# A change to a kernel

A Trainium2 kernel in Tile. Each change is traced through the code before it is run; then its result is given, and at the end why.

## The inputs

From the reference program:

~~~python
D_MODEL = 1024
BATCH = 1
SEQ = 512
DEPTH = 2
GRID_W = 64
CTX_LEN = 256
N_MIXERS = 2
N_MOD = 9
D_FF = 2816
GMLP_D_FF = 6 * D_MODEL
GMLP_HALF = GMLP_D_FF // 2
CHUNK = 128
GMLP_GROUPS = 8
HEAD_DIM = 128
N_HEADS = D_MODEL // HEAD_DIM
N_KV_HEADS = 2
Q_DIM = N_HEADS * HEAD_DIM
KV_DIM = N_KV_HEADS * HEAD_DIM
ROPE_THETA = 10000.0
Q_BLOCK = 128
LN_EPS = 1e-5
RMS_EPS = 1e-6
ALPHA = (2.0 * DEPTH) ** 0.25
BETA = (8.0 * DEPTH) ** -0.25
N_A = (DEPTH + 1) // 2
N_B = DEPTH // 2
kernel_name = "hybrid_gmlp_gqa_macaron_deepnorm_dit"
_drawn_inputs = setup_inputs
def setup_inputs(seed: int = 0) -> dict:
    key = jax.random.key(seed)
    ks = jax.random.split(key, 20)
    f32 = jnp.float32
    nrm = lambda k, shape, s: jax.random.normal(k, shape, f32) * s
    return {
        "x": nrm(ks[0], (BATCH, SEQ, D_MODEL), 1.0),
        "c": nrm(ks[1], (BATCH, D_MODEL), 1.0),
        "ctx": nrm(ks[2], (BATCH, CTX_LEN, D_MODEL), 1.0),
        "c_ctx": nrm(ks[3], (D_MODEL,), 1.0),
        "w_mod": nrm(ks[4], (DEPTH, D_MODEL, N_MOD * D_MODEL), D_MODEL ** -0.5),
        "b_mod": nrm(ks[5], (DEPTH, N_MOD * D_MODEL), 0.02),
        "ln_g": 1.0 + nrm(ks[6], (DEPTH, 3, D_MODEL), 0.02),
        "ln_b": nrm(ks[7], (DEPTH, 3, D_MODEL), 0.02),
        "ffn_w_in": nrm(ks[8], (DEPTH, 2, D_MODEL, 2 * D_FF), D_MODEL ** -0.5),
        "ffn_w_out": nrm(ks[9], (DEPTH, 2, D_FF, D_MODEL), BETA * D_FF ** -0.5),
        "gmlp_w_in": nrm(ks[10], (N_A, D_MODEL, GMLP_D_FF), D_MODEL ** -0.5),
        "gmlp_ln_g": 1.0 + nrm(ks[11], (N_A, GMLP_HALF), 0.02),
        "gmlp_ln_b": nrm(ks[12], (N_A, GMLP_HALF), 0.02),
        "gmlp_w_s": nrm(ks[13], (N_A, GMLP_GROUPS, CHUNK, CHUNK), CHUNK ** -0.5),
        "gmlp_b_s": 1.0 + nrm(ks[14], (N_A, GMLP_GROUPS, CHUNK), 0.02),
        "gmlp_w_out": nrm(ks[15], (N_A, GMLP_HALF, D_MODEL), BETA * GMLP_HALF ** -0.5),
        "attn_w_qkv": nrm(ks[16], (N_B, D_MODEL, Q_DIM + 2 * KV_DIM), D_MODEL ** -0.5),
        "attn_q_norm": 1.0 + nrm(ks[17], (N_B, HEAD_DIM), 0.02),
        "attn_k_norm": 1.0 + nrm(ks[18], (N_B, HEAD_DIM), 0.02),
        "attn_w_o": nrm(ks[19], (N_B, Q_DIM, D_MODEL), BETA * Q_DIM ** -0.5),
    }
def setup_inputs(seed=0):
    import zlib
    import numpy as np
    out = dict(_drawn_inputs(seed))
    spreads = {}
    factors = {'ctx': 6.167,
     'b_mod': 3.42,
     'gmlp_ln_g': 8.0,
     'gmlp_ln_b': 8.0,
     'gmlp_b_s': 8.0,
     'attn_q_norm': 8.0,
     'attn_k_norm': 8.0}
    for name, (base, spread) in spreads.items():
        noise = np.random.default_rng([zlib.crc32(name.encode()), seed]).standard_normal(out[name].shape)
        drawn = base * np.exp(spread * noise) if base else spread * noise
        out[name] = __import__('jax').numpy.asarray(drawn.astype(out[name].dtype))
    for name, factor in factors.items():
        out[name] = (out[name] * factor).astype(out[name].dtype)
    return out
~~~

## The kernel

This version passes the check below. Parts that the changes do not touch are left out, as marked.

~~~python
from contextlib import ExitStack, contextmanager, nullcontext
import concourse.bass as bass
import concourse.tile as tile
from concourse import bass_isa, mybir
from concourse.masks import make_identity
F32 = mybir.dt.float32
F32R = mybir.dt.float32r
AF = mybir.ActivationFunctionType
ALU = mybir.AluOpType
AX = mybir.AxisListType
P = 128
D = 1024
KD = D // P
LAT = 512
CTX = 256
NB_LAT = LAT // P
NB_CTX = CTX // P
NB = NB_LAT + NB_CTX
TOK = LAT + CTX
# ... lines 20 to 22 left out
GMLP_HALF = 3072
GMLP_CH = GMLP_HALF // P
GMLP_GROUPS = 8
HEAD_DIM = 128
N_HEADS = 8
N_KV = 2
GRID_W = 64
ALPHA = (2.0 * DEPTH) ** 0.25
LN_EPS = 1e-5
Z_EPS = LN_EPS / ALPHA**2
RMS_EPS = 1e-6
FF = D_FF // P
W_BUFS = 8
RAW_BUFS = 6
MRAW_BUFS = 3
ZRAW_BUFS = 3
READ_LATER, TURN_LATER = 4, 7
FIRST_OPEN = [(2, 0), (3, 0), (4, 0)]
SECOND_OPEN = [(2, 1), (0, 0), (3, 1), (1, 0), (4, 1), (0, 1), (5, 0), (1, 1), (5, 1)]
OPEN = [(0, 0), (1, 0), (0, 1), (2, 0), (1, 1), (3, 0), (2, 1), (4, 0), (3, 1), (5, 0), (4, 1), (5, 1)]
OPENED = 6
# ... lines 44 to 50 stand in the diff
    [(0, 2), (0, 3), (0, 4)],
    [(0, 5), (0, 6), (0, 7), (0, 8), (1, 0), (1, 1)],
    [(1, 5), (1, 2), (1, 3)],
    [(1, 6), (1, 4), (1, 7)],
    [],
    [(1, 8)],
]
class Pinned:
# ... lines 59 to 65 left out
class Backbone:
    def __init__(self, tc, io):
        self.tc, self.nc, self.io = tc, tc.nc, io
        nc = tc.nc
        self.pe, self.dve, self.act = Pinned(tc, nc.tensor), nc.vector, nc.scalar
        self.sp, self.pool = Pinned(tc, nc.sync), Pinned(tc, nc.gpsimd)
    def run(self):
        tc = self.tc
        with (
            tc.tile_pool(name="const", bufs=1) as self.const,
            tc.tile_pool(name="main", bufs=1) as self.main,
            tc.tile_pool(name="small", bufs=2) as self.small,
            tc.tile_pool(name="dram", bufs=1, space=bass.MemoryType.DRAM) as self.dram,
        ):
            with ExitStack() as self.psum_stack:
                self.psum_layout(0)
                self.body()
    def psum_layout(self, pairs):
        self.psum_stack.close()
# ... lines 85 to 87 left out
        return self.psum.tile([P, 512], F32, tag="ps", name="ps")
# ... lines 89 to 94 left out
    def sm(self, shape, name, bufs=4, dt=F32):
        if shape == [P]:
            name, bufs = "s512", 3
        return self.small.tile([P, *shape], dt, tag=name, name=name, bufs=bufs)
    def mm(self, out, lhsT, rhs, start, stop, **kw):
        self.pe.matmul(out, lhsT, rhs, start=start, stop=stop, **kw)
    def tp(self, out, in_):
        n = in_.shape[0]
        self.pe.transpose(out, in_, self.ident[0:n, 0:n])
    def split(self, hi, lo, src):
        i = self.act.copy(hi, src)
        self.dve.tensor_tensor(lo, src, hi.bitcast(F32), ALU.subtract)
        return i.ins
    def split_later(self, hi, lo, src, key=None):
        self.act.copy(hi, src)
        self.lows.append((key, lambda: self.dve.tensor_tensor(lo, src, hi.bitcast(F32), ALU.subtract)))
    def flush(self):
        lows, self.lows = self.lows, []
        for _, f in lows:
            f()
    def slot(self, post, n=1, fills=0):
# ... lines 116 to 126 stand in the diff
        if mul is None:
            self.dve.tensor_scalar(ve, var, eps, None, ALU.add)
        else:
            self.dve.tensor_scalar(ve, var, mul, eps, ALU.mult, ALU.add)
        self.last_rstd = self.nc.gpsimd.tensor_tensor(rs, ve, self.mhalf[:, 0:1].to_broadcast([P, n]), ALU.pow).ins
        return rs
    def weight_order(self):
        io = self.io
        jobs = []
        def ffn(l, s, strassen=True, kernel_start=False):
            wi = io["ffn_w_in"][l, s].rearrange("(k p) f -> p k f", p=P)
            wo = io["ffn_w_out"][l, s]
            def cut(o, f, half):
                return wi[:, 4 * half : 4 * half + 4, o + f * P : o + f * P + P]
            start = FIRST_OPEN + SECOND_OPEN if kernel_start else OPEN
            if strassen:
                jobs.append(("u", [cut(0, f, half) for f, half in start]))
            for f in range(FF):
                if strassen:
                    srcs = [cut(0, f, 0), cut(D_FF, f, 0), cut(D_FF, f, 1), cut(0, f, 1)]
                    jobs.append(("r" if f < OPENED else "s", srcs))
                else:
                    jobs.append(("u", [cut(o, f, half) for o in (0, D_FF) for half in range(2)]))
            if strassen:
                through(wo, FF)
            else:
                order = Acts.orders(FF, KEPT_LAT, READ_BACK_LAT)[0]
                out(wo, order[:-CLOSE_LAT], 1)
                out(wo, order[-CLOSE_LAT:], CLOSE_LAT)
        def piece(wo, f, half):
            return wo[f * P : f * P + P, half * 512 : half * 512 + 512]
        def out(wo, order, n):
            for x in range(0, len(order), n):
                jobs.append(("u", [piece(wo, f, half) for half in range(2) for f in order[x : x + n]]))
        def through(wo, n):
            for half, order in enumerate(Acts.orders(n, KEPT, READ_BACK)):
                jobs.append(("u", [piece(wo, f, half) for f in order]))
        wm = io["w_mod"][0].rearrange("(k p) f -> p k f", p=P)
        quarter = lambda q: [
            wm[:, 2 * j : 2 * j + 2, i * D + q * 256 : i * D + q * 256 + 256] for i in (1, 0) for j in range(4)
        ]
        ffn(0, 0, True, True)
        first = jobs.pop(0)[1]
# ... lines 170 to 177 left out
        for j in range(GMLP_CH):
            jobs.append(("u", us(j)))
        through(io["gmlp_w_out"][0], GMLP_CH)
# ... lines 181 to 191 left out
    def load_raw(self):
        while self.raw_live < RAW_BUFS and self.wsrc:
            src = self.wsrc.pop(0)
            raw = self.main.tile([P, 512], F32, tag="raw", bufs=RAW_BUFS, name="raw")
# ... lines 196 to 213 left out
    def units(self, jobs):
        dve = self.dve
        for kind, srcs in jobs:
# ... lines 217 to 227 left out
            dve.tensor_tensor(s1, u1, u2, ALU.add)
            dve.tensor_tensor(s2, s1, g1, ALU.subtract)
            yield self.unit_of(s2)
            dve.tensor_tensor(u1, g1, u1, ALU.subtract)
# ... lines 232 to 241 left out
            dve.tensor_tensor(s2, g2, s2, ALU.subtract)
# ... lines 243 to 245 left out
    def pump(self, most=9):
        while self.wlive + self.reserve < W_BUFS and most:
            w = next(self.unit, None)
            if w is None:
                return
            self.wready.append(w)
            self.wlive += 1
            most -= 1
    def weights(self, n):
        while len(self.wready) < n:
            assert self.wlive + self.reserve < W_BUFS
            self.pump(1)
        out, self.wready = self.wready[:n], self.wready[n:]
        if any(key is w for key, _ in self.lows for w in out):
            self.flush()
        return out
    def release(self, n):
        self.wlive -= n
    def filler_raw(self):
        while len(self.mraw) < MRAW_BUFS and self.mseq:
            raw = self.main.tile([P, 512], F32, tag="mraw", bufs=MRAW_BUFS, name="mraw")
            self.sp.dma_start(raw, self.mseq.pop(0))
            self.mraw.append(raw)
    def next_raw(self):
        self.filler_raw()
        return self.mraw.pop(0)
    def zplace(self):
        return self.main.tile([P, 512], F32, tag="zraw", bufs=ZRAW_BUFS, name="zraw")
    def acc(self):
        return self.main.tile([P, 512], F32, tag="acc", bufs=4, name="acc")
    def mod_unit(self, l, i):
        nc, io = self.nc, self.io
# ... lines 278 to 284 stand in the diff
                raw, dve = self.next_raw(), self.dve
                for c in range(nconds):
                    cs = self.cs[:, c * KD + k : c * KD + k + 1]
                    if k:
                        dve.scalar_tensor_tensor(accs[c], raw, cs, accs[c], ALU.mult, ALU.add)
                    else:
                        dve.tensor_scalar(accs[c], raw, cs, None, ALU.mult)
# ... lines 292 to 294 left out
            s = slice(half * 512, half * 512 + 512)
            for c in range(nconds):
                nc.gpsimd.partition_all_reduce(accs[c], accs[c], P, bass_isa.ReduceOp.add)
                nc.gpsimd.dma_start(m[c : c + 1, s], accs[c][0:1, :], accum_op=ALU.add)
            yield
        self.mod_sent.add((l, i))
        if i % 3 == 2:
            self.mod_done.add((l, i))
        elif {(l, i - i % 3), (l, i - i % 3 + 1)} <= self.mod_sent:
            self.later(READ_LATER, lambda: self.mod_columns(l, i - i % 3))
    def nconds(self, l, i):
        return 2 if (l, i) < (1, 5) else 1
    def mod_columns(self, l, i):
# ... lines 308 to 315 left out
        self.later(TURN_LATER - READ_LATER, finish)
    def later(self, n, f):
        self.pending.append([n, f])
    def residual(self, prev, nblocks):
        for b in range(nblocks):
            self.sp.dma_start(self.z[b], self.zsrc[b])
        if prev is None:
            return
        for half in range(2):
            s = slice(half * 512, half * 512 + 512)
            rows = []
            for name in ("ln_g", "ln_b"):
                row = self.zplace()
                src = self.io[name][prev[0], prev[1], s].unsqueeze(0)
                self.sp.dma_start(row, src.to_broadcast([P, 512]))
                rows.append(row)
            for _ in range(2 if half else 4):
                yield
            for b in range(nblocks):
                z = self.z[b][:, s]
                self.dve.tensor_tensor(z, z, rows[0], ALU.mult)
                self.dve.tensor_tensor(z, z, rows[1], ALU.add)
                yield
    def residual_begin(self, prev, nblocks):
        self.zsum = [self.dram.tile([P, D], F32, name=f"zsum{b}") for b in range(nblocks)]
# ... lines 341 to 347 stand in the diff
            self.sp.dma_start(gain, src.unsqueeze(0).to_broadcast([P, 512]))
        self.zseq = [(b, half) for half in range(2) for b in range(nblocks)]
        self.zraw = []
        self.z_raw()
    def z_raw(self):
        while len(self.zraw) < ZRAW_BUFS - 1 and self.zseq:
            b, half = self.zseq.pop(0)
            raw = self.zplace()
            self.sp.dma_start(raw, self.zsrc[b][:, half * 512 : half * 512 + 512])
            self.zraw.append((b, half, raw))
    def residual_step(self):
        if self.zraw:
            b, half, raw = self.zraw.pop(0)
            self.z_raw()
            self.dve.tensor_tensor(raw, raw, self.zgain[half], ALU.mult)
            self.add_to_z(b, half, raw)
    def add_to_z(self, b, half, src):
        s = slice(half * 512, half * 512 + 512)
        op = ALU.add if (b, half) in self.z_begun else ALU.bypass
        self.z_begun.add((b, half))
        self.nc.gpsimd.dma_start(self.zsum[b][:, s], src, accum_op=op)
    def begin_sublayer(self, n):
        mods = [self.mod_unit(*m) for m in MOD_PLAN[n]]
        self.mseq += [
            self.io["w_mod"][l, k * P : k * P + P, i * D + half * 512 : i * D + half * 512 + 512]
# ... lines 373 to 379 left out
    def fill(self, n=1):
        for _ in range(n):
            with self.behind():
                for x in self.pending:
                    x[0] -= 1
                due = [x for x in self.pending if x[0] < 0]
                self.pending = [x for x in self.pending if x[0] >= 0]
                for _, f in due:
                    f()
                next(self.filler, None)
    @contextmanager
    def behind(self):
        with ExitStack() as stack:
            for i in (self.last_rstd, self.last_low):
                if i is not None:
                    stack.enter_context(self.tc.issue_after(i))
            yield
    def need(self, *units):
        for u in units:
            while u not in self.mod_done:
                self.fill()
    def load_gate(self, l, i, nblocks):
        self.need((l, i))
        gate = self.main.tile([P, 2, D], F32, tag="gate", bufs=1, name="gate")
        for c in range(2 if nblocks > NB_LAT else 1):
            self.sp.dma_start(gate[:, c], self.mods[l, i][c : c + 1, :].to_broadcast([P, D]))
        self.gate = gate
    def mod_vectors(self, l, i, nconds, prev):
# ... lines 408 to 411 left out
        scale = self.modT[l][:, 0:nconds, (i + 1) * KD : (i + 2) * KD]
# ... lines 413 to 444 left out
        ps = self.bank()
# ... lines 446 to 461 left out
        for b, half, ps, on_dve in parts:
# ... lines 463 to 476 left out
        banks = [self.h_transposes(b, half) for half in range(2)]
        for low in self.h_modulate((b, 0, banks[0], False), (b, 1, banks[1], True)):
            self.last_low = low().ins
    def combine(self):
        sub = lambda out, a, b: self.dve.tensor_tensor(out, a, b, ALU.subtract)
        cut = lambda t: t[:, :].rearrange("p (k t) -> p k t", t=P)
# ... lines 483 to 546 left out
    def norm_stats(self, st):
        mv = self.sm([2], "mv")
        self.dve.bn_aggr(mv, st)
        return mv, self.rstd(mv[:, 1:2], 1, eps=Z_EPS)
    def norm_bias(self, mv, rs):
        nb = self.sm([1], "nb")
        self.dve.scalar_tensor_tensor(nb, mv[:, 0:1], -1.0, rs, ALU.mult, ALU.mult)
        return nb
    def products(self, ps, b, acts, ws, first=True, last=True):
        n = len(acts)
        for f in range(n):
            ahi, alo = acts[f](b)
            w = ws[f]
            self.mm(ps, ahi, w[:, 0], first and f == 0, False)
            self.mm(ps, ahi, w[:, 1], False, False)
            self.mm(ps, alo, w[:, 0], False, last and f == n - 1)
    def gated(self, b, half, ps, factor, tmp=None):
# ... lines 564 to 570 left out
        ps = self.bank()
        self.products(ps, b, acts, ws)
        self.add_to_z(b, half, self.gated(b, half, ps, factor))
    def add_gated(self, b, half, ps, factor, st):
        z = self.z[b][:, half * 512 : half * 512 + 512]
        self.dve.tensor_tensor(z, z, self.gated(b, half, ps, factor), ALU.add)
        self.dve.bn_stats(st[:, half], z)
    def close(self, b, banks, acts, ws, factor, st, first=True):
        n = len(acts)
        for half in range(2):
            self.products(banks[half], b, acts, ws[half * n : half * n + n], first)
        return [lambda half=half: self.add_gated(b, half, banks[half], factor, st) for half in range(2)]
    def stats(self, nblocks):
        st = self.sm([NB, 2, 6], "st", 1)
        return [st[:, b] for b in range(nblocks)]
    def out_proj(self, acts, l, i, factor, end, prev, gate_at=2):
# ... lines 587 to 592 left out
        st = self.stats(NB)
        banks, adds = {}, []
        for half, order in enumerate(orders):
            body = n - CLOSE * half
            for x in range(body):
                f = order[x]
                (w,) = self.weights(1)
                for b in range(NB):
                    if not x:
                        if half:
                            z = self.z[b][:, 0:512]
                            adds.append((b, z, self.gated(b, 0, banks[b], factor)))
                        banks[b] = self.bank()
                    self.products(banks[b], b, [acts.of(f)], [w], x == 0, x == n - 1)
                    if b == 2:
                        self.flush()
                        self.pump(1)
                        acts.prepare(half, x + AHEAD)
                self.release(1)
                self.flush()
                if not half and x == 1:
                    residual = self.residual(prev, NB)
                    next(residual, None)
                if not half and x == gate_at:
                    self.load_gate(l, i + 2, NB)
                if adds and x:
                    b, z, tmp = adds.pop(0)
                    self.dve.tensor_tensor(z, z, tmp, ALU.add)
                    self.dve.bn_stats(st[b][:, 0], z)
                else:
                    next(residual, None)
                if not half or x > 3:
                    acts.feed(half, 3 - half)
                if half or x < n - 2:
                    self.fill(1)
        rest = [acts.of(f) for f in orders[1][n - CLOSE :]]
        ws = self.weights(CLOSE)
        self.flush()
        self.pump()
        self.pin(False)
        def closing(b):
            self.products(banks[b], b, rest, ws, False)
            if b == NB - 1:
                self.release(CLOSE)
                self.pump()
            return [lambda: self.add_gated(b, 1, banks[b], factor, st[b])], st[b]
        end.run(NB, closing)
    def out_proj_latent(self, acts, l, i, factor, end, prev):
        n = acts.n
        order = acts.orders(n, KEPT_LAT, READ_BACK_LAT)[0]
        acts.feed(0, 4)
        self.new_z(NB_LAT)
        residual = iter(())
        banks = {}
        for x in range(n - CLOSE_LAT):
            ws = self.weights(2)
            for b in range(NB_LAT):
                for half in range(2):
                    if not x:
                        banks[b, half] = self.bank()
                    self.products(banks[b, half], b, [acts.of(order[x])], ws[half : half + 1], x == 0, False)
                if b % 2:
                    self.flush()
                    self.pump(1)
                    if b == 1:
                        acts.prepare(0, x + AHEAD)
                        next(residual, None)
            self.release(2)
            acts.feed(0, 4)
            if x == 1:
# ... lines 663 to 678 stand in the diff
    def product(self, ps, name, go_on=False):
        (w,) = self.weights(1)
        while name not in self.made:
            next(self.combining, None)
        c = self.comb[name]
        for k in range(4):
            s = slice(k * P, k * P + P)
            first, last = not go_on and k == 0, k == 3
# ... lines 687 to 689 left out
            self.mm(ps, w[:, 1, s], c[:, 0, k], False, last, **kw)
    def part_bank(self):
        return self.bank()[:, 0:HT]
    def open_half(self, f, half):
        if not half:
            self.new_pieces(f)
            v, g = self.pieces.pop(0), self.pieces.pop(0)
# ... lines 697 to 704 left out
    def new_pieces(self, f):
# ... lines 706 to 711 left out
        elif f == 4:
            self.pieces += [self.q(512)[:, 0:HT] for _ in range(2)]
        elif f == 5:
            self.pieces += [self.acc()[:, 0:HT] for _ in range(2)]
    def opening(self, seq):
        self.pin(True)
        self.combining = self.combine()
        for f, half in seq:
            self.slot(self.open_half(f, half), 1)
            self.release(1)
    def tile_strassen(self, place, opened, fills):
        act, dve = self.act, self.dve
        T1, T2 = slice(0, HT), slice(HT, TOK)
        temp = lambda: self.q(512)[:, 0:HT]
        def step(ps, name, post, go_on=False, fills=0):
            self.product(ps, name, go_on)
            self.slot(post, 2, fills)
            self.release(1)
        add = lambda out, a, b: dve.tensor_tensor(out, a, b, ALU.add)
        if opened is None:
# ... lines 732 to 744 left out
        for _ in self.combining or ():
# ... lines 746 to 761 left out
    def ffn(self, l, i, nblocks, end, prev):
# ... lines 763 to 765 left out
        acts = Acts(self, FF, TOK, KEPT, READ_BACK, f"act{l}{i}_")
# ... lines 767 to 777 left out
    def in_proj(self, out, ws, cols, first=True, last=True):
# ... lines 779 to 785 left out
    def opening_latent(self):
        ws = [self.weights(4) for _ in range(2)]
        banks = [[self.bank(), self.bank()] for _ in range(2)]
        early, late = slice(0, 2 * P), slice(2 * P, LAT)
# ... lines 790 to 803 left out
    def ffn_latent(self, l, i, nblocks, end, prev):
        acts = Acts(self, FF, LAT, KEPT_LAT, READ_BACK_LAT, f"act{l}{i}_")
        cols = slice(0, LAT)
# ... lines 807 to 822 left out
        for f in range(f, FF):
            pg, pu = self.bank(), self.bank()
            self.in_proj(pg, self.weights(2), cols)
            self.release(2)
            self.flush()
            self.pump(2)
            self.fill()
            s = gate_part(pg)
            self.in_proj(pu, self.weights(2), cols)
            self.release(2)
            self.flush()
            self.pump(2)
            up_part(*acts.place(f), s, pu)
        self.out_proj_latent(acts, l, i, 0.5, end, prev)
    def token_proj(self, blocks, evacuate, fills=1, between=None):
        banks = {}
        def part(w, k, b):
            s = slice(b * P, b * P + P)
# ... lines 841 to 846 left out
        elif between is not None:
# ... lines 848 to 851 left out
        if len(groups) > 1:
            ws = self.weights(KD)
        for group in groups:
            for b in group:
                banks[b] = self.bank()
            for k in range(KD):
                w = ws[k] if len(groups) > 1 else self.weights(1)[0]
                for b in group:
                    part(w, k, b)
                    if k == KD - 1:
                        if b == group[0]:
                            self.flush()
                        evacuate(b, banks[b])
                self.flush()
                if group is groups[-1]:
                    self.release(1)
                    if k < KD - 1:
                        self.pump(2)
                    self.fill(fills + int(fills and k == 4))
            self.hook()
        self.pump(2)
    def gmlp(self, l, i, nblocks, end, prev):
        nc, io, dve, act = self.nc, self.io, self.dve, self.act
        CC = GMLP_HALF // 512
        spill = [self.dram.tile([TOK, 512], F32, name=f"v_spill{cc}") for cc in range(CC)]
        vst = [self.const.tile([P, CC, 6], F32, name=f"vst{b}") for b in range(NB)]
# ... lines 878 to 891 stand in the diff
            ps = self.bank()
            self.mm(ps[:, 0 : 2 * P], self.ones, wT, True, True)
            dve.tensor_copy(r, ps[:, 0:P])
            dve.tensor_tensor(r, r, ps[:, P : 2 * P], ALU.add)
            yield wT, r, bs
        for cc in range(CC):
            def evacuate(b, ps):
                v = self.q(512)
                self.act.activation(v, ps, AF.Gelu)
                self.dve.bn_stats(vst[b][:, cc], v)
                nc.gpsimd.dma_start(spill[cc][b * P : b * P + P, :], v)
# ... lines 903 to 915 stand in the diff
        vraw = []
        def fetch(j):
            if j < GMLP_CH:
                vr = vbox[:, j % 3]
                src = spill[j // 4][:, (j % 4) * P : (j % 4) * P + P].rearrange("(b p) c -> p b c", p=P)
                self.sp.dma_start(vr, src)
                vraw.append((j, vr))
        def normed(on_act=NB):
            j, vr = vraw.pop(0)
            for b in range(NB):
                n, r = nb[:, b : b + 1], rs[:, b : b + 1]
                if b < on_act:
                    act.activation(vr[:, b], vr[:, b], AF.Identity, bias=n, scale=r)
                else:
                    dve.tensor_scalar(vr[:, b], vr[:, b], r, n, ALU.mult, ALU.add)
# ... lines 931 to 937 left out
        for b in range(NB):
            mv = self.sm([2], "mv")
            dve.bn_aggr(mv, vst[b])
            dve.tensor_copy(mean[:, b : b + 1], mv[:, 0:1])
            dve.tensor_copy(var[:, b : b + 1], mv[:, 1:2])
        rs = self.rstd(var, NB)
        nb = self.const.tile([P, NB], F32, name="v_nb")
        dve.scalar_tensor_tensor(nb, mean, -1.0, rs, ALU.mult, ALU.mult)
# ... lines 946 to 956 left out
        def project():
            ws = self.weights(2)
            banks = [self.part_bank(), self.part_bank()]
            for x, ps in enumerate(banks):
                self.in_proj(ps, ws, slice(x * HT, x * HT + HT))
            self.release(2)
            return banks
        vns = [normed(3)]
        for j in range(GMLP_CH):
            g = j // 3
            if j % 3 == 0:
                if j:
                    grp = grp_next
# ... lines 970 to 975 stand in the diff
            mix = spatial(vn, wT)
            if j and j + 1 < GMLP_CH:
                us.append(project())
            banks = us.pop(0)
            fetch(j + 2)
            m, done = acts.place(j)
            base = self.sm([P], "base", 2)
            dve.scalar_tensor_tensor(base, r, self.sguT[:, GMLP_CH + j : GMLP_CH + j + 1], bs, ALU.mult, ALU.add)
# ... lines 984 to 986 left out
            base3 = base[:, :].unsqueeze(1).to_broadcast([P, 2, P])
            for step in range(2):
                for bb in range(NB // 2):
                    ph = mix[bb][:, :].rearrange("p (b s t) -> p b s t", s=2, t=P)
                    so = S3[:, 2 * bb : 2 * bb + 2]
                    dve.scalar_tensor_tensor(
                        so, ph[:, :, step], gain, so if step else base3, ALU.mult, ALU.add
                    )
            if j + 1 < GMLP_CH:
                vns.append(normed(NB if j else 3))
            for x, ps in enumerate(banks):
                cols = slice(x * HT, x * HT + HT)
                act.activation(u[:, cols], ps, AF.Gelu)
                to = (u if m is None else m)[:, cols]
                dve.tensor_tensor(to, u[:, cols], S[:, cols], ALU.mult)
                done(cols, to)
# ... lines 1003 to 1008 stand in the diff
        self.act.activation(sq, x, AF.Square)
        ss = self.sm([nh], f"ss{nh}")
        self.dve.tensor_reduce(ss, sq.rearrange("p (h d) -> p h d", d=P), AX.X, ALU.add)
        return self.rstd(ss, nh, mul=1.0 / HEAD_DIM, eps=RMS_EPS)
    def rope(self, x, b):
        dve = self.dve
        t = self.rope_t[:, b].unsqueeze(1).to_broadcast([P, N_KV, 2, 64])
        w = self.q(2, N_KV, 2, 64)
        x1, x2 = x[:, :, 0:64], x[:, :, 64:128]
        for n, y in enumerate((x1, x2)):
            dve.tensor_tensor(w[:, n], y.unsqueeze(2).to_broadcast([P, N_KV, 2, 64]), t, ALU.mult)
        dve.tensor_tensor(x1, w[:, 0, :, 0], w[:, 1, :, 1], ALU.subtract)
        dve.tensor_tensor(x2, w[:, 0, :, 1], w[:, 1, :, 0], ALU.add)
    def rope_tables(self):
        self.rope_q = []
        for n in range(2):
            t = self.main.tile([P, NB_LAT, 2, 64], F32, tag="sums", bufs=2, name="rope_q")
            g = self.qk_gain[:, 0, n * 64 : n * 64 + 64].unsqueeze(1).to_broadcast([P, NB_LAT, 64])
            for x in range(2):
                self.dve.tensor_tensor(t[:, :, x], self.rope_t[:, :, x], g, ALU.mult)
            self.rope_q.append(t)
    def rope_gain(self, x, b):
        dve = self.dve
        w = [self.q(4, 2, 64) for _ in range(2)]
        x1, x2 = x[:, :, 0:64], x[:, :, 64:128]
        for n, y in enumerate((x1, x2)):
            t = self.rope_q[n][:, b].unsqueeze(1).to_broadcast([P, 4, 2, 64])
            dve.tensor_tensor(w[n], y.unsqueeze(2).to_broadcast([P, 4, 2, 64]), t, ALU.mult)
        dve.tensor_tensor(x1, w[0][:, :, 0], w[1][:, :, 1], ALU.subtract)
        dve.tensor_tensor(x2, w[0][:, :, 1], w[1][:, :, 0], ALU.add)
    def transposed(self, src, dst):
        n = len(src)
        ps = self.bank()
        for x in range(n):
            self.tp(ps[:, x * P : x * P + P], src[x])
        view = ps[:, 0 : n * P].rearrange("p (n t) -> p n t", t=P)
        return lambda: self.split(dst[0], dst[1], view)
    def attention(self, l, i, nblocks, end, prev):
        nc, io, dve, act = self.nc, self.io, self.dve, self.act
# ... lines 1048 to 1055 left out
        self.residual_begin(prev, nblocks)
        self.token_proj(range(NB), kv_out, 1)
        self.rope_t = self.acc()[:, :].rearrange("p (b s f) -> p b s f", b=NB_LAT, s=2)
        self.sp.dma_start(self.rope_t, io["rope"].rearrange("(b p) s f -> p b s f", p=P))
        for b in range(NB):
            k = ks[:, b].rearrange("p (h d) -> p h d", d=P)
            rs = self.rms(ks[:, b], N_KV)
            for h in range(N_KV):
                dve.scalar_tensor_tensor(k[:, h], k[:, h], rs[:, h : h + 1], self.qk_gain[:, 1], ALU.mult, ALU.mult)
            if b < NB_LAT:
# ... lines 1066 to 1077 left out
        def q_norm(half, b):
            q = q_tok[half][b]
            q_rs[half, b] = self.rms(q.rearrange("p h d -> p (h d)"), 4)
            self.rope_gain(q, b)
# ... lines 1082 to 1108 left out
        def scores(n):
# ... lines 1110 to 1117 left out
            nm = self.sm([1], "nm")
            dve.tensor_reduce(nm, sc[:, 0:TOK], AX.X, ALU.max, negate=True)
            rs = q_rs[h // 4, b][:, h % 4 : h % 4 + 1]
            dve.tensor_tensor(nm, nm, rs, ALU.mult)
            return n, sc, nm, rs
        def softmax(n, sc, nm, rs):
            p = pring[:, (n + 2) % 4]
            su = self.sm([1], "su")
            act.activation(p, sc[:, 0:TOK], AF.Exp, bias=nm, scale=rs, accum_out=su)
# ... lines 1127 to 1129 left out
            else:
                dve.tensor_scalar(p, p, su, None, ALU.mult)
            return p
        GROUPS = ((0, 4), (4, NB))
        def probs(n, p):
            o = slice((n % 2) * P, (n % 2) * P + P)
# ... lines 1136 to 1142 left out
        def values(pr):
# ... lines 1144 to 1157 left out
            c = slice(b * P, b * P + 2 * P)
# ... lines 1159 to 1163 left out
                for h in range(4)
            ]
        def first_scores():
            for b in range(2):
                q_transposed(0, b)
            for n in range(AHEAD):
                state[n] = softmax(*scores(n))
        AHEAD, PAIRS = 3, 2
# ... lines 1172 to 1185 stand in the diff
        new_qT(1, 0)
        new_qT(1, 1)
        pT = [self.box("pT")[:, :].rearrange("p (x t c) -> p x t c", x=2, t=NB) for _ in range(2)]
        out_at = {17: (0,), 19: (1,), 21: (2, 3)}
        queue = []
        def step():
            if queue and next(queue[0], self) is self:
                queue.pop(0)
                step()
        for n in range(len(units)):
            if n < 12 and n % 3 == 1:
                q_norm(1, n // 3)
            if n + AHEAD < len(units):
                sc = scores(n + AHEAD)
                todo = probs(n, state.pop(n))
                for f in todo:
                    f()
                state[n + AHEAD] = softmax(*sc)
            else:
                for f in probs(n, state.pop(n)):
# ... lines 1206 to 1209 left out
            if n < 14 and n >= 4 and n % 3 == 1:
                q_transposed(1, n // 3 - 1)
                if n == 13:
                    self.load_gate(l, i + 2, NB_LAT)
            for b in out_at.get(n, ()):
                if b == 0:
                    wo = self.weights(8)
                    acts = outputs(0)
                for half in range(2):
                    self.accumulate(b, half, acts, wo[4 * half : 4 * half + 4], 1.0)
                if b == NB_LAT - 1:
                    self.release(8)
            if n % 2:
                self.pump(2)
            if n >= 2 and n % 3 == 2:
                self.residual_step()
        wo = self.weights(8)
        self.psum_layout(0)
        self.new_z(nblocks)
        for b in range(nblocks):
            self.sp.dma_start(self.z[b], self.zsum[b])
        st = self.stats(nblocks)
        def closing(b):
# ... lines 1233 to 1236 left out
            return self.close(b, banks, outputs(1), wo, 1.0, st[b]), st[b]
        end.run(NB_LAT, closing)
        self.release(8)
    def setup(self):
        nc, io, const = self.nc, self.io, self.const
# ... lines 1242 to 1282 left out
    def vectors_rest(self):
        io = self.io
# ... lines 1285 to 1290 left out
        def rest():
# ... lines 1292 to 1295 left out
    def start(self):
        io, act, dve = self.io, self.act, self.dve
# ... lines 1298 to 1306 left out
        def gemv(q):
# ... lines 1308 to 1319 left out
            rs = self.q(512)
# ... lines 1321 to 1356 left out
        for q in range(4):
            rs = gemv(q)
# ... lines 1359 to 1365 left out
            if q:
                post = self.open_half(*FIRST_OPEN[q - 1])
# ... lines 1368 to 1377 left out
    def body(self):
# ... lines 1379 to 1386 left out
        plan = [
# ... lines 1388 to 1391 left out
            (self.attention, 1, 3, NB_LAT, "c"),
            (self.ffn_latent, 1, 6, NB_LAT, "l"),
        ]
        x = [self.io["x"][0, b * P : b * P + P] for b in range(NB_LAT)]
        self.zsrc = x + [self.io["ctx"][0, b * P : b * P + P] for b in range(NB_CTX)]
        prev = None
        for n, (f, l, i, nblocks, _) in enumerate(plan):
            self.begin_sublayer(n)
            end = End(self, n, l, i // 3, plan[n + 1] if n + 1 < len(plan) else None)
            f(l, i, nblocks, end, prev)
            prev = (l, i // 3)
class Acts:
    def __init__(self, k, n, ntok, keep, back, name):
        self.k, self.n, self.ntok, self.back = k, n, ntok, back
        self.per, self.keep, self.free = 3072 // (2 * ntok), keep, n - keep
        self.dram = [k.dram.tile([P, ntok], F32, name=f"{name}{f}") for f in range(self.free)]
        self.at, self.raw, self.order, self.fresh = {}, {}, Acts.orders(n, keep, back), 0
# ... lines 1409 to 1414 left out
    def parts(self):
        box = self.k.box("acts")
        return box[:, :].rearrange("p (n x t) -> p n x t", n=self.per, x=2)
    def place(self, f):
        k = self.k
        if f < self.free:
# ... lines 1421 to 1424 left out
            def done(cols, src):
                if cols.stop == self.ntok:
                    k.pool.dma_start(self.dram[f], to)
            return to, done
        x = (f - self.free) % self.per
        if not x:
            self.last = self.parts()
        m = self.at[f] = self.last[:, x]
        return None, lambda cols, src: k.split_later(m[:, 0, cols], m[:, 1, cols], src)
    def feed(self, half, most):
        wanted = self.wanted[half]
        while len(self.raw) < most and wanted:
            f = wanted.pop(0)
            parts = []
# ... lines 1439 to 1445 stand in the diff
        if x >= self.n:
            return
        f = self.order[half][x]
        if f in self.raw:
            if f % self.per == 0 or not self.fresh:
                self.box, self.fresh = self.parts(), self.per
            m = self.at[f] = self.box[:, self.per - self.fresh]
            self.fresh -= 1
            for cols, raw in self.raw.pop(f):
                self.k.split_later(m[:, 0, cols], m[:, 1, cols], raw)
    def of(self, f):
        m = self.at[f]
        return lambda b: (m[:, 0, b * P : b * P + P], m[:, 1, b * P : b * P + P])
class End:
    def __init__(self, k, n, l, j, nxt):
        self.k, self.n, self.l, self.j, self.nxt = k, n, l, j, nxt
    def begin(self, nblocks):
        k = self.k
        for _ in k.filler:
            pass
        if self.nxt is None:
            rows = k.box("rows", F32)
            self.g, self.b = rows[:, 0:D], rows[:, D : 2 * D]
            for t, name in ((self.g, "ln_g"), (self.b, "ln_b")):
                k.sp.dma_start(t, k.io[name][self.l, self.j].unsqueeze(0).to_broadcast([P, D]))
            return
        f, l, i, blocks, kind = self.nxt
        k.need((l, i), (l, i + 1))
        k.mod_vectors(l, i, 1 if kind == "l" else 2, self.l * 3 + self.j)
        k.new_h("s" if kind == "s" else "c", LAT if kind == "l" else TOK)
        k.zhat = [k.dram.tile([P, D], F32, name=f"zhat{self.n}_{b}") for b in range(blocks)]
        self.early = HALF if kind == "s" else NB_LAT
    def run(self, nblocks, close):
        self.begin(nblocks)
        (self.last if self.nxt is None else self.inner)(nblocks, close)
        self.k.zsrc = self.k.zhat
    def inner(self, nblocks, close):
        k = self.k
        lows = []
        for b in range(nblocks):
            adds, st = close(b)
            adds[0]()
            if lows:
                lows.pop(0)()
            for add in adds[1:]:
                add()
            mv, rs = k.norm_stats(st)
            final = b == nblocks - 1 and nblocks == NB_LAT
            if 0 < b <= self.early:
                banks = [k.h_transposes(b - 1, half) for half in range(2)]
                if final:
                    parts = [(b - 1, 0, banks[0], False), (b - 1, 1, banks[1], True)]
                    nb = k.norm_bias(mv, rs)
                    k.act.activation(k.z[b], k.z[b], AF.Identity, bias=nb, scale=rs)
                    lows += k.h_modulate(*parts)
                else:
                    lows += k.h_modulate((b - 1, 0, banks[0], False))
                    nb = k.norm_bias(mv, rs)
                    lows.pop(0)()
                    lows += k.h_modulate((b - 1, 1, banks[1], False))
            else:
                nb = k.norm_bias(mv, rs)
            if not final:
                k.act.activation(k.z[b], k.z[b], AF.Identity, bias=nb, scale=rs)
# ... lines 1510 to 1513 left out
        if k.kind != "s":
            made = min(self.early, nblocks - 1)
            k.hooks = [lambda b=b: k.make_h(b) for b in range(made, nblocks)]
    def last(self, nblocks, close):
        k = self.k
        late = None
        k.dve = Pinned(k.tc, k.nc.vector)
        for b in range(nblocks):
# ... lines 1522 to 1543 stand in the diff
    "x", "c", "ctx", "c_ctx", "w_mod", "b_mod", "ln_g", "ln_b", "ffn_w_in", "ffn_w_out",
    "gmlp_w_in", "gmlp_ln_g", "gmlp_ln_b", "gmlp_w_s", "gmlp_b_s", "gmlp_w_out",
    "attn_w_qkv", "attn_q_norm", "attn_k_norm", "attn_w_o",
]
def rope_table():
    import numpy as np
    quarter = HEAD_DIM // 4
    freqs = (10000.0 ** (-np.arange(quarter, dtype=np.float32) / np.float32(quarter))).astype(np.float32)
    t = np.arange(LAT)
    rows, cols = (t // GRID_W).astype(np.float32), (t % GRID_W).astype(np.float32)
    ang = np.concatenate([rows[:, None] * freqs, cols[:, None] * freqs], axis=1)
    return np.ascontiguousarray(np.stack([np.cos(ang), np.sin(ang)], axis=1).astype(np.float32))
def kernel(**inputs):
# ... lines 1557 to 1560 left out
    arrays, io = {}, {}
# ... lines 1562 to 1564 left out
        io[name] = nc.dram_tensor(
            f"in_{name}_dram", a.shape, mybir.dt.from_np(a.dtype), kind="ExternalInput"
        ).ap()
    io["out"] = nc.dram_tensor("out_0_dram", (1, LAT, D), F32, kind="ExternalOutput").ap()
# ... lines 1569 to 1572 left out
~~~

## The check

Each version is built for the chip and then run in the instruction-level simulator with its race detector on. The run must end, and the outputs must be finite and agree with the reference within bounds. A version can fail by a data race, a semaphore race, a deadlock, NaN or inf, wrong values, a read of memory that it has not written, or a refusal by the build. The simulator fills memory that was never written with NaN and refuses most reads of bytes that still belong to an earlier tile. Tile gives a tile its slot at its first write; tiles of one tag take their slots in the order in which the code first writes them, while other ready work may be reordered; a deadlock over slots is found when the kernel is built.

## Change 1, to the kernel above

~~~diff
--- before.py
+++ after.py
@@ -44,7 +44,7 @@
 KEPT, READ_BACK = 4, 10
 KEPT_LAT, READ_BACK_LAT = 12, 9
 AHEAD = 3
-CLOSE, CLOSE_LAT = 6, 4
+CLOSE, CLOSE_LAT = 6, 8
 HALF = 3
 HT = HALF * P
 MOD_PLAN = [
@@ -116,11 +116,12 @@
         self.flush()
         self.pump(n)
         if self.combining is not None:
+            post()
             if next(self.combining, self) is self:
                 self.combining = None
         else:
             self.fill(fills)
-        post()
+            post()
     def rstd(self, var, n, mul=None, eps=LN_EPS):
         ve = self.sm([n], f"ve{n}")
         rs = self.sm([n], f"rs{n}", 8 if n == 4 else 4)
@@ -278,7 +279,7 @@
         nconds = self.nconds(l, i)
         m = self.mods[l, i] = self.dram.tile([2, D], F32, name=f"mod{l}{i}")
         for c in range(nconds):
-            nc.gpsimd.dma_start(m[c : c + 1, :], io["b_mod"][l, i * D : i * D + D].unsqueeze(0))
+            self.pool.dma_start(m[c : c + 1, :], io["b_mod"][l, i * D : i * D + D].unsqueeze(0))
         for half in range(2):
             accs = [self.acc() for _ in range(nconds)]
             for k in range(KD):
@@ -341,7 +342,7 @@
         self.z_begun = {(b, half) for b in range(nblocks) for half in range(2)}
         bias = self.io["ln_b"][prev[0], prev[1]].unsqueeze(0).to_broadcast([P, D])
         for b in range(nblocks):
-            self.nc.gpsimd.dma_start(self.zsum[b], bias)
+            self.pool.dma_start(self.zsum[b], bias)
         self.zgain = [self.acc(), self.acc()]
         for half, gain in enumerate(self.zgain):
             src = self.io["ln_g"][prev[0], prev[1], half * 512 : half * 512 + 512]
@@ -663,16 +664,33 @@
                 residual = self.residual(prev, NB_LAT)
                 next(residual, None)
                 self.load_gate(l, i + 2, NB_LAT)
-        for x in range(n - CLOSE_LAT, n):
-            acts.prepare(0, x)
-        rest = [acts.of(f) for f in order[n - CLOSE_LAT :]]
-        ws = self.weights(2 * CLOSE_LAT)
+        st = self.stats(NB_LAT)
+        end.begin(NB_LAT)
+        x = n - CLOSE_LAT + AHEAD
+        ws = self.weights(CLOSE_LAT)
+        rest = order[n - CLOSE_LAT :]
+        for b in range(NB_LAT):
+            for k in range(0, CLOSE_LAT, 2):
+                fs = rest[k : k + 2]
+                self.products(banks[b, 0], b, [acts.of(f) for f in fs], ws[k : k + 2], False, k == CLOSE_LAT - 2)
+                self.flush()
+                if not b:
+                    acts.feed(0, 4)
+                    for _ in range(2):
+                        acts.prepare(0, x)
+                        x += 1
+                if b == NB_LAT - 1:
+                    self.release(2)
+                    self.pump(2)
+            self.add_gated(b, 0, banks[b, 0], factor, st[b])
+        self.flush()
+        ws = self.weights(CLOSE_LAT)
         self.flush()
         self.pin(False)
-        st = self.stats(NB_LAT)
         def closing(b):
-            return self.close(b, [banks[b, 0], banks[b, 1]], rest, ws, factor, st[b], False), st[b]
-        end.run(NB_LAT, closing)
+            self.products(banks[b, 1], b, [acts.of(f) for f in rest], ws, False)
+            return [lambda: self.add_gated(b, 1, banks[b, 1], factor, st[b])], st[b]
+        end.last(NB_LAT, closing)
     def hook(self):
         if self.hooks:
             self.hooks.pop(0)()
@@ -878,14 +896,17 @@
         vbox = self.box("v", F32)
         bias = vbox[:, 3 * TOK : 3 * TOK + 4 * P].rearrange("p (n t) -> p n t", n=4)
         vbox = vbox[:, 0 : 3 * TOK].rearrange("p (n b t) -> p n b t", n=3, b=NB)
+        ws_raw = {}
+        def load_ws(g):
+            if g < GMLP_GROUPS:
+                wg = ws_raw[g] = self.sm([P], "w_s")
+                self.sp.dma_start(wg, io["gmlp_w_s"][0, g])
         def group(g):
-            wg = self.sm([P], "w_s")
-            self.sp.dma_start(wg, io["gmlp_w_s"][0, g])
             bs, r = bias[:, g % 2], bias[:, 2 + g % 2]
             self.sp.dma_start(bs, io["gmlp_b_s"][0, g].unsqueeze(0).to_broadcast([P, P]))
             yield
             ps = self.bank()
-            self.tp(ps[:, 0:P], wg)
+            self.tp(ps[:, 0:P], ws_raw.pop(g))
             wT = self.main.tile([P, 2, P], F32R, tag="sums", bufs=2, name="w_sT")
             self.split(wT[:, 0], wT[:, 1], ps[:, 0:P])
             yield
@@ -903,13 +924,15 @@
             if not cc:
                 self.filler_raw()
             if cc == CC - 1:
+                load_ws(0)
                 following = group(0)
                 next(following)
+                self.later(4, lambda: next(following))
             self.pin(cc > 0)
             self.token_proj(range(NB), evacuate)
         self.pin(False)
-        next(following)
         grp = next(following)
+        load_ws(1)
         acts = Acts(self, GMLP_CH, TOK, KEPT, READ_BACK, f"act{l}{i}_")
         nbox = self.box("vn")[:, :].rearrange("p (n x b t) -> p n x b t", n=2, x=2, b=NB)
         sbox = self.box("su", F32)[:, :].rearrange("p (n t) -> p n t", n=4)
@@ -970,6 +993,8 @@
                 following = group(g + 1) if g + 1 < GMLP_GROUPS else iter((None, None, None))
             wT, r, bs = grp
             grp_next = next(following)
+            if j % 3 == 2:
+                load_ws(g + 2)
             vn = vns.pop(0)
             if not j:
                 us = [project(), project()]
@@ -1003,6 +1028,7 @@
                 self.flush()
             with nullcontext() if j else self.tc.issue_after(self.last_split):
                 self.pump()
+            self.fill(int(0 < j < GMLP_CH - 1))
         self.out_proj(acts, l, i, 1.0, end, prev)
     def rms(self, x, nh):
         sq = self.q(512)[:, 0 : nh * P]
@@ -1172,14 +1198,16 @@
         state, o_t, qT, boxes, q_rs = {}, {}, {}, [], {}
         q_proj(0)
         new_qT(0, 0)
-        for b in range(NB_LAT):
-            q_norm(0, b)
         self.psum_layout(PAIRS)
         q1 = self.main.tile([P, NB_LAT, 4, P], F32, tag="gate", bufs=1, name="q_tok")
         q_tok.append([q1[:, b] for b in range(NB_LAT)])
         for x in range(N_KV):
             k_transposed(x)
+        for b in range(2):
+            q_norm(0, b)
         q_proj(1, between=first_scores)
+        for b in range(2, NB_LAT):
+            q_norm(0, b)
         new_qT(0, 1)
         for b in (2, 3):
             q_transposed(0, b)
@@ -1439,7 +1467,7 @@
             for o in range(0, self.ntok, self.width):
                 raw = self.k.q(512)[:, 0 : self.width]
                 cols = slice(o, o + self.width)
-                self.k.pool.dma_start(raw, self.dram[f][:, cols])
+                self.k.sp.dma_start(raw, self.dram[f][:, cols])
                 parts.append((cols, raw))
             self.raw[f] = parts
     def prepare(self, half, x):
@@ -1522,22 +1550,27 @@
             adds, st = close(b)
             for add in adds:
                 add()
-            mv, rs = k.norm_stats(st)
+            mv = k.sm([2], "mv")
+            k.dve.bn_aggr(mv, st)
+            rs = k.rstd(mv[:, 1:2], 1, eps=Z_EPS)
             if late:
                 late()
+            if b == nblocks - 1:
+                z, mu = k.z[b], mv[:, 0:1]
+                for s in (slice(0, 512), slice(512, D)):
+                    k.dve.scalar_tensor_tensor(z[:, s], z[:, s], mu, self.g[:, s], ALU.subtract, ALU.mult)
+                for s in (slice(0, 512), slice(512, D)):
+                    k.dve.scalar_tensor_tensor(z[:, s], z[:, s], rs, self.b[:, s], ALU.mult, ALU.add)
+                    k.sp.dma_start(k.io["out"][0, b * P : b * P + P, s], z[:, s])
+                break
             nb = k.norm_bias(mv, rs)
             def late(b=b, rs=rs, nb=nb):
-                cut = 512 if b < nblocks - 1 else 768
-                for eng, s in ((k.dve, slice(0, cut)), (k.nc.gpsimd, slice(cut, D))):
+                for eng, s in ((k.dve, slice(0, 512)), (k.nc.gpsimd, slice(512, D))):
                     z = k.z[b][:, s]
-                    if b == nblocks - 1 and eng is k.dve:
-                        eng.tensor_scalar(z, z, rs, nb, ALU.mult, ALU.add)
-                    else:
-                        k.act.activation(z, z, AF.Identity, bias=nb, scale=rs)
+                    k.act.activation(z, z, AF.Identity, bias=nb, scale=rs)
                     eng.tensor_tensor(z, z, self.g[:, s], ALU.mult)
                     eng.tensor_tensor(z, z, self.b[:, s], ALU.add)
                     k.sp.dma_start(k.io["out"][0, b * P : b * P + P, s], z)
-        late()
 def backbone(tc, io):
     Backbone(tc, io).run()
 _INS = [
~~~

### Trace

1. The hunks, in order.
- `CLOSE_LAT` 4 to 8: tag of weight units (`W_BUFS = 8`), `weight_order`, loop bound of `out_proj_latent`.
- `slot`: `post()` moves before `next(self.combining, self)`.
- `mod_unit`, `residual_begin`: two DRAM DMAs go through `self.pool` (pinned GpSimd).
- `out_proj_latent`: close split into half 0, then half 1; `end.begin` early, `end.last` called directly; banks, `acts` boxes, "rows" box, `z`, `st`.
- `gmlp`: `load_ws` split from `group`; tag "s512" (3 slots); `self.later(4, ...)`; added `self.fill`.
- `attention`: `q_norm(0, b)` moved after `psum_layout`, blocks 2, 3 after `q_proj(1)`.
- `Acts.feed`: read-back DMA from Pool to SP.
- `End.last`: last block normalised in two `scalar_tensor_tensor` passes.

2. Is `end.last` right for every caller? The `plan` comprises six sublayers (`MOD_PLAN` has six rows). The last is `ffn_latent, 1, 6`. Layer 1's first FFN still needs context tokens for keys, so it takes `ffn`; the first four rows of `plan` are left out. For the last row `nxt` is None, and `run` would pick `self.last` too.

3. Weights. `FF = 22`; body runs x = 0..13, two units each. `out(wo, order[-8:], 8)` yields 8 pieces of half 0, then 8 of half 1, each in `order`. `ws = self.weights(8)` needs `wlive + reserve < 8` until 8 are ready; the old code took `2 * 4 = 8` at the same point, after `release(2)` of the last trip. Block 3 releases 2 and pumps 2 four times, so the 8 half-1 units are ready. Each release follows the last `products` reading those units: k=0 frees ws[0:2], k=6 frees ws[6:8]. Flags: `first` False; `last` True at k=6 and f == n-1. Half 1 ends with default `last=True`. Each bank gets 14 + 8 = 22 chunks.

4. Activations prepared in time? Body prepares x+3 = 3..16. Close starts at x = 22-8+3 = 17; `rest` = order[14..21]. Block 0:
- k=0 uses 14, 15; prepares 17, 18.
- k=2 uses 16, 17; `flush` follows that `products`. The low half of 17 comes from `split_later`, appended to `self.lows` after the k=0 `flush`.

So between `prepare(0, 17)` and the `products` reading order[17], the printed code has no flush: `acts.of(f)` and `products` do not call it. `products` reads `alo` in `self.mm(ps, alo, w[:, 0], ...)`. The same pattern: k=2 prepares 19, 20, then k=4 uses 18, 19. 18 is flushed by then, 19 is not. k=4 prepares 21, k=6 uses 20, 21, with 21 unflushed. This bites only when `f in self.raw`, that is, when order[17], [19] or [21] is a chunk read back from DRAM.

5. Which chunks are those? `free = 22 - 12 = 10` chunks go to DRAM, 12 are kept in boxes, `READ_BACK_LAT = 9`. `Acts.orders` is left out. The printed lines constrain it: `per = 3072 // 1024 = 3`, and `prepare` takes new boxes of the same name "acts" as the kept chunks occupy (4 boxes). `out_proj` shows feeds for half 0 during the early trips. Two cases: if about nine read-back chunks come after a few kept ones and the rest of the kept ones close the order, positions 17..21 have no `raw` and `prepare` does nothing. If the kept 12 come first, positions 12..21 are read back, and 17 is read with its low half unwritten. The old code ran `for x in range(n - CLOSE_LAT, n): acts.prepare(0, x)` with `flush` after `weights`, and the new code adds `acts.feed(0, 4)` in the close. Both indicate that the tail holds read-back chunks, so the case must be followed.

6. Recheck of step 4's order of lines. Inside the k loop: `products`, `self.flush()`, then feed and prepare. For b = 0 there is no pump or `weights` call that flushes; `feed` only issues DMAs. `split_later` does `self.act.copy(hi, src)` at once and defers `tensor_tensor(lo, ...)`. Step 4 stands: at k=2 the matmul on `m[:, 1, 0:128]` of order[17] is traced before the subtract that writes it. Tile orders by trace, so the subtract comes after the read. In a box taken from `parts()`, those bytes belong to an earlier tile or were never written. `feed(0, 4)` keeps up to four raws, so 17..20 are in `raw` when prepared if they are read-back chunks. With the body loop the distance was three trips with flushes between; two per trip with lead 3 leaves the second of each pair one trip ahead only for 18 and 20, and 17, 19, 21 are prepared directly before use.

7. Can read-back chunks avoid 17, 19, 21? Ten spilled chunks in 22 positions. The spilled chunks need four further boxes, which reuse slots as kept boxes are consumed; that favours kept chunks early. The order may also start with the last spilled and interleave. The printed lines do not fix this.

8. gMLP. `later(4, ...)` sets count 4; each fill lowers it, due below 0, the fifth fill. `token_proj` gives at least 9 fills over k = 0..7, so it fires at k=4's first fill. The step takes a bank while six are live: seven of eight. Then `grp = next(following)` yields the third item. `load_ws(1)` precedes group 1's transpose at j=1; `load_ws(g + 2)` at j=2 precedes group 2's at j=4. Tag "s512": w_s(2) is written at j=2, and at j=4 its transpose is traced before `base`(4). For w_s(1): `base`(0), transpose at j=1, `base`(1). No cycle among printed lines; other users of the tag are left out.

9. Attention. `first_scores` needs `q_norm` of blocks 0, 1, now traced before `q_proj(1)`; three units are scored, and blocks 2, 3 are normed before `q_transposed(0, 2)`. `rms` and `rope_gain` use no PSUM, so the move across `psum_layout` is harmless.

10. `End.last`. `(z - mu) * g * rs + b` equals the layer norm. All SBUF operands start at partition 0. `late` of block 2 runs before the branch. `mv` has 4 slots. DMA engine swaps copy fp32 without cast or accumulate, legal on SP, and Tile tracks the DRAM tiles. `slot`: `post()` evacuates the bank already produced; earlier placement keeps its inputs written.

11. Weighing. The forecast is that the matmul of block 0, k=2 reads the low half of order[17] before its deferred subtract, in a fresh box tile, which the simulator refuses as bytes not written by that tile. It holds on every schedule if the tail is read back; `Acts.orders` decides that. Slot deadlock from the early "rows" box ranks below.

Verdict before the run: it reads memory that it has not written, or goes out of bounds (chance of passing: 42 in 100).

### Result

The version read memory that it had not written, or went out of bounds.

~~~text
RuntimeError: Attempt to read data for sbuf tensor acts_26099 (id: 3341) accessed memory that's potentially conflicting with
  - pT_22076 (line 92, 
~~~

## Trying a fix

Steps 4 and 6 found it: acts_26099 (id 3341) likely is a read-back box whose unflushed low half still shows pT_22076's bytes; the message is cut after "line 92,". A flush after each prepare supplies it. Fourteen trips also advance `residual` 13 times, not 14: drain it.

~~~diff
--- before.py
+++ after.py
@@ -665,4 +665,6 @@
                 next(residual, None)
                 self.load_gate(l, i + 2, NB_LAT)
+        for _ in residual:
+            pass
         st = self.stats(NB_LAT)
         end.begin(NB_LAT)
@@ -680,4 +682,5 @@
                         acts.prepare(0, x)
                         x += 1
+                    self.flush()
                 if b == NB_LAT - 1:
                     self.release(2)
~~~

Each subtract for order[17], [19] and [21] is now traced before the matmul that reads it, in a box already allocated for the high half, so no slot is added. Draining `residual` applies gain and bias to half 1 of block 3, which would otherwise give wrong values. The left-out `Acts.orders`, the early "rows" box and the untested numbers elsewhere remain as risks. Chance of passing: 83 in 100.

The patched version passed the check.

The pass bears out the missing flush; it was not run on a chip. It does not prove the drain of `residual`; with `ln_g` near 1 and `ln_b` near 0, the bounds may let a missed step through. "A flush after each prepare" is in fact one after each pair. The patch cures the fault: the added flush comes right after an earlier one, so it can trace only subtracts queued by `prepare`, and the drain touches only `z`.

## Why change 1 failed

The rule comes from the code: `split_later` writes the high half at once (`self.act.copy(hi, src)`), while the subtract for the low half is traced only by `flush()`. The original kernel ran all remaining `prepare` calls, then `self.flush()`, before `closing`.

A second rule rests on the printed count: a generator that does work between its yields must be advanced until its last piece of work is done. The original body had 18 trips, enough for `residual`; no run reported the shortfall.

A chip would be harmed too: the matmul would add stale bytes as the low part into block 0's half-0 bank (size of the error not run).

The trace in hindsight. Steps 4 and 6 decided it, by noting that no flush stands between `prepare(0, 17)` and the `products` that reads it.

Steps 5 and 7 rested on the left-out `Acts.orders`; the refusal and the patched pass together show that at least one of positions 17, 19, 21 is read back, but not which. Steps 2 and 8 rested on left-out `plan` rows and other users of "s512". The slot deadlock suspected in step 11 is absent: the patched version keeps the early `end.begin` and builds. Step 3 counted the body's trips for the weights, but no step counted them for `residual`.

To carry over. When a change alters the lead between `prepare` and use, or how many chunks a trip consumes, list each index and check that a `flush()` is traced between its `split_later` and the first matmul that reads the low half. When it shortens a loop, count the steps of the generators that the loop advances.
